# A change to a kernel

A Trainium2 kernel in raw Bass. Each change is traced through the code before it is run; then its result is given, and at the end why.

## The inputs

From the reference program:

~~~python
D_MODEL = 1024
BATCH = 1
SEQ = 512
DEPTH = 1
LRU_WIDTH = 512
LRU_BLOCKS = 8
LRU_BLOCK_DIM = LRU_WIDTH // LRU_BLOCKS
LRU_CONV = 4
LRU_C = 8.0
N_HEADS = 8
HEAD_DIM = 64
ATT_WIDTH = N_HEADS * HEAD_DIM
MIX_WIDTH = LRU_WIDTH + ATT_WIDTH
IN_WIDTH = 2 * LRU_WIDTH + 3 * ATT_WIDTH
MOBA_BLOCK = 256
MOBA_TOPK = 3
Q_CHUNK = 32
D_FF = 3072
FFN_CONV = 3
PLE_DIM = 256
EPS = 1e-6
NEG = -1e30
kernel_name = "hymba_rglru_moba_convffn_ple"
_drawn_inputs = setup_inputs
def setup_inputs(seed: int = 0) -> dict:
    key = jax.random.key(seed)
    ks = jax.random.split(key, 24)
    f32 = jnp.float32
    def nrm(k, shape, scale):
        return jax.random.normal(k, shape, f32) * scale
    def gain(k, shape):
        return 1.0 + 0.05 * jax.random.normal(k, shape, f32)
    u = jax.random.uniform(ks[9], (DEPTH, LRU_WIDTH), f32, 0.9, 0.999)
    a0 = u ** (1.0 / LRU_C)
    lru_lambda = jnp.log(a0) - jnp.log1p(-a0)
    return {
        "x": nrm(ks[0], (BATCH, SEQ, D_MODEL), 1.0),
        "p": nrm(ks[1], (DEPTH, BATCH, SEQ, PLE_DIM), 1.0),
        "ln_mix": gain(ks[2], (DEPTH, D_MODEL)),
        "w_in": nrm(ks[3], (DEPTH, D_MODEL, IN_WIDTH), D_MODEL ** -0.5),
        "conv_w": nrm(ks[4], (DEPTH, LRU_CONV, LRU_WIDTH), LRU_CONV ** -0.5),
        "conv_b": nrm(ks[5], (DEPTH, LRU_WIDTH), 0.01),
        "gate_a_w": nrm(ks[6], (DEPTH, LRU_BLOCKS, LRU_BLOCK_DIM, LRU_BLOCK_DIM), LRU_BLOCK_DIM ** -0.5),
        "gate_a_b": nrm(ks[7], (DEPTH, LRU_WIDTH), 0.01),
        "gate_x_w": nrm(ks[8], (DEPTH, LRU_BLOCKS, LRU_BLOCK_DIM, LRU_BLOCK_DIM), LRU_BLOCK_DIM ** -0.5),
        "gate_x_b": nrm(ks[10], (DEPTH, LRU_WIDTH), 0.01),
        "lru_lambda": lru_lambda,
        "q_gain": gain(ks[11], (DEPTH, HEAD_DIM)),
        "k_gain": gain(ks[12], (DEPTH, HEAD_DIM)),
        "w_out": nrm(ks[13], (DEPTH, MIX_WIDTH, D_MODEL), MIX_WIDTH ** -0.5),
        "ln_ffn": gain(ks[14], (DEPTH, D_MODEL)),
        "w_up": nrm(ks[15], (DEPTH, D_MODEL, 2 * D_FF), D_MODEL ** -0.5),
        "ffn_conv_w": nrm(ks[16], (DEPTH, FFN_CONV, D_FF), FFN_CONV ** -0.5),
        "ffn_conv_b": nrm(ks[17], (DEPTH, D_FF), 0.01),
        "w_down": nrm(ks[18], (DEPTH, D_FF, D_MODEL), D_FF ** -0.5),
        "ln_ple": gain(ks[19], (DEPTH, D_MODEL)),
        "w_ple_gate": nrm(ks[20], (DEPTH, D_MODEL, D_MODEL), D_MODEL ** -0.5),
        "w_ple_proj": nrm(ks[21], (DEPTH, PLE_DIM, D_MODEL), PLE_DIM ** -0.5),
    }
def setup_inputs(seed=0):
    import zlib
    import numpy as np
    out = dict(_drawn_inputs(seed))
    spreads = {}
    factors = {'gate_a_b': 64.0,
     'gate_x_b': 60.922,
     'q_gain': 6.474,
     'k_gain': 7.162,
     'ffn_conv_b': 8.0,
     'ln_ple': 7.356,
     'conv_b': 2.798}
    for name, (base, spread) in spreads.items():
        noise = np.random.default_rng([zlib.crc32(name.encode()), seed]).standard_normal(out[name].shape)
        drawn = base * np.exp(spread * noise) if base else spread * noise
        out[name] = __import__('jax').numpy.asarray(drawn.astype(out[name].dtype))
    for name, factor in factors.items():
        out[name] = (out[name] * factor).astype(out[name].dtype)
    return out
~~~

## The kernel

This version passes the check below. Parts that the changes do not touch are left out, as marked.

~~~python
from contextlib import ExitStack
import concourse.bass as bass
from concourse import mybir
F32 = mybir.dt.float32
F32R = mybir.dt.float32r
I32 = mybir.dt.int32
ALU = mybir.AluOpType
ACT = mybir.ActivationFunctionType
AX = mybir.AxisListType
P = 128
T = 512
TT = T // P
# ... lines 13 to 15 left out
LT = LRU // P
# ... lines 17 to 20 left out
FT = FF // P
# ... lines 22 to 26 left out
KB = 1024
# ... lines 28 to 34 left out
C_UP = C_OA + 4
PHASES = 3
PH_CHUNKS = 2 * FT // PHASES + KD
PH_PAIRS = FT // PHASES // 2
C_PP = C_UP + PHASES * PH_CHUNKS
# ... lines 40 to 42 left out
V_LN_MIX, V_CONV_W, V_CONV_B, V_BA, V_BX, V_LAM = 0, 8, 24, 28, 32, 40
V_LN_FFN, V_LN_PLE, V_QG, V_KG, NA = 44, 52, 60, 61, 62
V_FCW, V_FCB, NB = NA, NA + 3 * FT, 4 * FT
# ... lines 46 to 73 left out
HALF = T // 2
# ... lines 75 to 79 left out
def down_index(c):
    ph, i = divmod(c - C_UP, PH_CHUNKS)
    return ph * KD + i - 16 if 0 <= ph < PHASES and i >= 16 else None
def whole_count(c):
    if c < C_UP:
        return c - (RING - 1)
    return c - (RING - 1) - KD * min((c - C_UP) // PH_CHUNKS, PHASES)
def slope(h):
    return 2.0 ** (-8.0 * (h + 1) / HEADS)
def build(nc, x, x_t, p_t, lead_in, weights, vectors, gates, out):
    with ExitStack() as ctx:
# ... lines 91 to 94 left out
        def sem(name):
            return ctx.enter_context(nc.semaphore(name))
# ... lines 97 to 102 left out
        BIG = 96 * KB
# ... lines 104 to 125 left out
        ahi = at("ahi", [P, PH_PAIRS, 7, HALF], BIG, F32R)
        alo = at("alo", [P, PH_PAIRS, 7, HALF], BIG + 28 * KB, F32R)
# ... lines 128 to 137 left out
        ts = at("ts", [P, 5, HALF], 207 * KB)
# ... lines 139 to 187 left out
        wg_ok = sem("wg_ok")
        ident_ok, dist_ok, pool_step = sem("ident_ok"), sem("dist_ok"), sem("pool_step")
        sp_step, sp_ok = sem("sp_step"), sem("sp_ok")
        exp_lam, exp_ok_lru, row_sq = sem("exp_lam"), sem("exp_ok_lru"), sem("row_sq")
        u_hi, u_lo = sem("u_hi"), sem("u_lo")
        ss_step, ms_ok, std_ok, rstd_ok = sem("ss_step"), sem("ms_ok"), sem("std_ok"), sem("rstd_ok")
        ones_ok, rstd_split, acc_split = sem("ones_ok"), sem("rstd_split"), sem("acc_split")
        diag_ok, bc_done, rbc_ok = sem("diag_ok"), sem("bc_done"), sem("rbc_ok")
        lx_ok = sem("lx_ok")
        xs_ok, tap_ok, conv_step, gs_ok, gelu_ok = (sem(n) for n in ("xs_ok", "tap_ok", "conv_step", "gs_ok", "gelu_ok"))
        gw_hi, gw_lo, xc_hi, xc_lo = sem("gw_hi"), sem("gw_lo"), sem("xc_hi"), sem("xc_lo")
        gates_done, r_ok, i_ok, tanh_ok, sqrt_ok = (sem(n) for n in ("gates_done", "r_ok", "i_ok", "tanh_ok", "sqrt_ok"))
        den_ok, lru_step, y_ok, y_hi, y_lo = (sem(n) for n in ("den_ok", "lru_step", "y_ok", "y_hi", "y_lo"))
        sq_ok, red_ok, qk_step, qk_ms, qk_std, qk_norm_ok = (
            sem(n) for n in ("sq_ok", "red_ok", "qk_step", "qk_ms", "qk_std", "qk_norm_ok"))
        qk_t, qkT_hi, qkT_lo = sem("qk_t"), sem("qkT_hi"), sem("qkT_lo")
        q_out, q_low, q_up = sem("q_out"), sem("q_low"), sem("q_up")
        k_out = [sem(f"k_out{p}") for p in range(1, PAIRS)]
        k_two = [sem(f"k_two{p}") for p in range(1, PAIRS)]
        low_ok = sem("low_ok")
        v_rows, s_mid, v_hi, v_lo, qg_ok = sem("v_rows"), sem("s_mid"), sem("v_hi"), sem("v_lo"), sem("qg_ok")
        s_done, logit_ok, exp_ok, rinv_ok, prob_ok, top_ok = (
            sem(n) for n in ("s_done", "logit_ok", "exp_ok", "rinv_ok", "prob_ok", "top_ok"))
        pt_done, prT_hi, prT_lo, pv_done = (sem(n) for n in ("pt_done", "prT_hi", "prT_lo", "pv_done"))
        pv_moved, att_ok, att_hi, att_lo = (sem(n) for n in ("pv_moved", "att_ok", "att_hi", "att_lo"))
        half_done = sem("half_done")
        part_ok = sem("part_ok")
        res_add = sem("res_add")
# ... lines 216 to 221 stand in the diff
        last_done, left_out = sem("last_done"), sem("left_out")
        gate_ok, sig_ok, mul_ok, fin_ok, out_done = (sem(n) for n in ("gate_ok", "sig_ok", "mul_ok", "fin_ok", "out_done"))
        block = ctx.enter_context(nc.Block())
        @block.sync
        def _(sp):
            def load(c, s):
                if isinstance(c, int) and c < 2 * RING:
                    sp.wait_ge(half_lo, 2 * (c - RING) + 3)
                elif isinstance(c, int) and down_index(c - RING) is not None:
                    sp.wait_ge(d_lo, 2 * (down_index(c - RING) + 1))
                    sp.wait_ge(w_sum, 2 * (down_index(c - RING) + 1))
                elif isinstance(c, int):
                    sp.wait_ge(w_lo, whole_count(c - RING))
                else:
                    sp.wait_ge(w_lo, c - (2 * RING - 1))
                sp.dma_start(raw[s][:, :], weights[bass.ds(c * P, P), :]).then_inc(raw_in[s], 16)
            def load_slab(k):
                sp.dma_start(res[:, k, :], x_t[:, k, :]).then_inc(slab_in[k], 16)
            def load_x(j):
                sp.dma_start(xtok[:, j, :], x[j * P:(j + 1) * P, :]).then_inc(x_in[j], 16)
            def load_half(k):
                half_cols = slice((k % 2) * LRU, (k % 2 + 1) * LRU)
                sp.dma_start(raw[k // 2][:, half_cols], weights[(k // 2) * P:(k // 2 + 1) * P, half_cols]).then_inc(half_in[k], 16)
            load_slab(0)
            sp.dma_start(raw[0][:, 2 * P:LRU], weights[0:P, 2 * P:LRU]).then_inc(half_in[KD], 16)
            load_slab(1)
            load_half(1)
            load_slab(2)
            load_half(2)
            sp.dma_start(vec[:, :], vectors[:, :]).then_inc(vec_in, 16)
# ... lines 252 to 266 left out
            sp.dma_start(gw[:, :, :], gates[:, :, :]).then_inc(gw_in, 16)
            for m in range(1, LT):
                load(C_GL + m, m)
            with sp.Fori(2, C_OL // RING) as i:
# ... lines 271 to 275 left out
            sp.wait_ge(qkT_lo, PAIRS)
            for p in range(1, PAIRS):
                sp.dma_start(q_spare[p][upper, :].bitcast(F32), qT[0][lower, p, :].bitcast(F32)).then_inc(q_out, 16)
            sp.wait_ge(q_out, 16 * (PAIRS - 1))
            for p in range(1, PAIRS):
                sp.dma_start(qT[0][lower, p, :].bitcast(F32), qT[1][upper, p, :].bitcast(F32)).then_inc(q_low, 16)
            load(C_OL + 3, (C_OL + 3) % RING)
            sp.wait_ge(q_low, 16 * (PAIRS - 1))
            for p in range(1, PAIRS):
                sp.dma_start(qT[1][upper, p, :].bitcast(F32), q_spare[p][upper, :].bitcast(F32)).then_inc(q_up, 16)
            load(C_OA, C_OA % RING)
            sp.wait_ge(q_up, 16 * (PAIRS - 1))
            def key_out(p):
                sp.wait_ge(qkT_lo, PAIRS + p + 1)
                for half in (upper, lower):
                    sp.dma_start(k_more[p][half, :, :].bitcast(F32), kT[p][lower, :, :].bitcast(F32)).then_inc(k_out[p - 1], 16)
            def key_twice(p):
                sp.wait_ge(k_out[p - 1], 32)
                sp.dma_start(kT[p][lower, :, :].bitcast(F32), kT[p][upper, :, :].bitcast(F32)).then_inc(k_two[p - 1], 16)
            key_out(1)
            key_out(2)
            key_twice(1)
            load(C_OA + 1, (C_OA + 1) % RING)
            key_out(3)
            key_twice(2)
            load(C_OA + 2, (C_OA + 2) % RING)
            key_twice(3)
            load(C_OA + 3, (C_OA + 3) % RING)
# ... lines 304 to 310 stand in the diff
                sp.dma_start(out[:, m, :], fin[:, m, :]).then_inc(out_done, 16)
            sp.wait_ge(fin_ok, KD)
            sp.dma_start(out[:, KD - 1, T // 2:T], fin[:, KD - 1, T // 2:T]).then_inc(out_done, 16)
            sp.wait_ge(out_done, 16 * (KD + 1))
        @block.gpsimd
        def _(pool):
            nc.gpsimd.memset(ones[:, :], 1.0).then_inc(ident_ok, 1)
            nc.gpsimd.memset(ident[:, :], 0.0).then_inc(pool_step, 1)
            pool.wait_ge(pool_step, 1)
            nc.gpsimd.affine_select(out=ident[:, :], in_=ident[:, :], compare_op=ALU.not_equal, fill=1.0, base=0,
                                    pattern=[[-1, P]], channel_multiplier=1).then_inc(ident_ok, 1)
            nc.gpsimd.iota(iota[:, :], pattern=[[1, T]], base=-(T - P), channel_multiplier=-1).then_inc(pool_step, 1)
            pool.wait_ge(pool_step, 2)
            nc.gpsimd.tensor_copy(dist[:, :], iota[:, :]).then_inc(pool_step, 1)
            pool.wait_ge(pool_step, 3)
            nc.gpsimd.affine_select(out=dist[:, :], in_=dist[:, :], compare_op=ALU.is_ge, fill=NEG, base=T - P,
                                    pattern=[[-1, T]], channel_multiplier=1).then_inc(dist_ok, 1)
            def lo_part(c, s):
                pool.wait_ge(w_hi, whole_count(c) if isinstance(c, int) else c - (RING - 1))
                nc.gpsimd.tensor_tensor(wlo[s][:, 0:CW // 2], raw[s][:, 0:CW // 2], whi[s][:, 0:CW // 2].bitcast(F32), ALU.subtract)
                nc.gpsimd.tensor_tensor(wlo[s][:, CW // 2:CW], raw[s][:, CW // 2:CW], whi[s][:, CW // 2:CW].bitcast(F32),
                                        ALU.subtract).then_inc(w_lo, 1)
            for n in range(KD + 1):
                k = max(n - 1, 0)
                w = slice(n * 2 * P if n else P, (n + 1) * 2 * P) if n < 2 else slice((k % 2) * LRU, (k % 2 + 1) * LRU)
                pool.wait_ge(half_hi, n + 1)
                nc.gpsimd.tensor_tensor(wlo[k // 2][:, w], raw[k // 2][:, w] if n else lead[:, KD + P:KD + 2 * P],
                                        whi[k // 2][:, w].bitcast(F32), ALU.subtract).then_inc(half_lo, 1)
# ... lines 339 to 353 left out
                nc.gpsimd.tensor_copy(whi[s][:, :], raw[s][:, :]).then_inc(w_hi, 1)
                lo_part(c, s)
            pool.wait_ge(prob_ok, 4)
            both_parts(C_OA, 0)
            pool.wait_ge(prob_ok, 6)
            both_parts(C_OA + 1, 1)
            att_split(0)
            pool.wait_ge(prob_ok, 10)
            both_parts(C_OA + 2, 2)
            att_split(1)
            pool.wait_ge(prob_ok, 14)
            both_parts(C_OA + 3, 3)
            att_split(2)
            def first_sum(n):
                c = down_chunk(n)
                s, quarter = c % RING, raw[c % RING][:, :].rearrange("p (b w) -> p b w", w=HALF)
                pool.wait_ge(raw_in[s], 16 * (c // RING))
                if n >= RING:
                    pool.wait_ge(x_low[n % RING], 16 * (n // RING))
                nc.gpsimd.tensor_tensor(ws[n % RING][:, 4, :], quarter[:, 2, :], quarter[:, 3, :], ALU.add).then_inc(s1_ok, 1)
            def down_low(n):
                s = down_chunk(n) % RING
                pool.wait_ge(d_hi, 4 * n + 1)
                nc.gpsimd.tensor_tensor(wlo[s][:, 0:CW // 2], raw[s][:, CW // 2:CW], whi[s][:, 0:CW // 2].bitcast(F32),
                                        ALU.subtract).then_inc(d_lo, 1)
                pool.wait_ge(d_hi, 4 * n + 2)
                nc.gpsimd.tensor_tensor(wlo[s][:, CW // 2:CW], ws[n % RING][:, 0:2, :].rearrange("p b w -> p (b w)"),
# ... lines 381 to 388 stand in the diff
                    lo_part(c, c % RING)
                for i in range(KD):
                    if i < KD - 1:
                        first_sum(KD * ph + i + 1)
                    down_low(KD * ph + i)
            for c in range(C_PP, N_CHUNKS):
                lo_part(c, c % RING)
            left = slice(0, T // 2)
            pool.wait_ge(mul_ok, KD)
            nc.gpsimd.tensor_tensor(fin[:, KD - 1, left], sg[:, KD - 1, left], res[:, KD - 1, left], ALU.add).then_inc(left_out, 1)
        @block.scalar
        def _(act):
            act.dma_start(lead[:, :], lead_in[:, :]).then_inc(half_in[0], 16)
            def hi_part(c, s, use_done=True):
                act.wait_ge(raw_in[s], (c - s) * (16 // RING) if not isinstance(c, int) else 16 * (c // RING))
                if use_done:
                    act.wait_ge(chunk_done, c - (RING - 1))
                nc.scalar.activation(whi[s][:, :], raw[s][:, :], ACT.Copy).then_inc(w_hi, 1)
            def square_x(j):
                act.wait_ge(x_in[j], 16)
                if j:
                    act.wait_ge(row_sq, j - 1)
                nc.scalar.activation(junk[0][:, :], xtok[:, j, :], ACT.Square, accum_out=ss1[:, j:j + 1]).then_inc(row_sq, 1)
            def norm_x(c):
                act.wait_ge(slab_in[c], 16)
                nc.scalar.activation(uhi[:, c, :], res[:, c, :], ACT.Copy,
                                     scale=lead[:, c:c + 1]).then_inc(u_hi, 1)
            def hi_half(k):
                h = slice((k % 2) * LRU, (k % 2 + 1) * LRU)
                act.wait_ge(half_in[k], 16)
                nc.scalar.activation(whi[k // 2][:, h], raw[k // 2][:, h], ACT.Copy).then_inc(half_hi, 1)
            act.wait_ge(ident_ok, 1)
            nc.scalar.activation(ones_r[:, :], ones[:, :], ACT.Copy).then_inc(ones_ok, 1)
            act.wait_ge(half_in[0], 16)
            norm_x(0)
            act.wait_ge(half_hi, 2)
            for k in range(1, KD):
                norm_x(k)
                hi_half(k)
                if k == 4:
                    act.wait_ge(sp_step, 1)
                    nc.scalar.activation(e4, az4, ACT.Exp, scale=-1.0).then_inc(exp_lam, 1)
# ... lines 431 to 438 left out
            for j in range(TT):
                nc.scalar.activation(diag_hi[:, j * P:(j + 1) * P], ident[:, :], ACT.Copy,
                                     scale=rstd_hi[:, j:j + 1].bitcast(F32)).then_inc(diag_ok, 1)
            for j in range(TT):
                nc.scalar.activation(diag_lo[:, j * P:(j + 1) * P], ident[:, :], ACT.Copy, scale=rstd_lo[:, j:j + 1]).then_inc(diag_ok, 1)
            hi_part(5, 1)
            hi_part(6, 2)
            def tap(m):
                act.wait_ge(xs_ok, m + 1)
                nc.scalar.activation(bank[m][:, :], lq[:, m, :], ACT.Identity,
                                     bias=vec[:, V_CONV_B + m:V_CONV_B + m + 1],
                                     scale=vec[:, V_CONV_W + 3 * LT + m:V_CONV_W + 3 * LT + m + 1]).then_inc(tap_ok, 1)
            def keep_conv(m):
                act.wait_ge(conv_step, 3 * (m + 1))
                if m < 2:
                    nc.scalar.activation(xchi[:, m, :], bank[m][:, :], ACT.Copy).then_inc(xc_hi, 1)
                nc.scalar.activation(lx[:, m, :], bank[m][:, :], ACT.Copy).then_inc(lx_ok, 1)
            def hi_conv(m):
                act.wait_ge(lx_ok, m + 1)
                act.wait_ge(gates_done, 2)
                nc.scalar.activation(xchi[:, m % 2, :], lx[:, m, :], ACT.Copy).then_inc(xc_hi, 1)
# ... lines 460 to 464 left out
            nc.scalar.activation(gwhi[:, :, :], gw[:, :, :], ACT.Copy).then_inc(gw_hi, 1)
# ... lines 466 to 479 left out
            for m in range(LT):
                act.wait_ge(gates_done, m + 1)
                b = 4 + 2 * (m % 2)
                for e in range(2):
                    r = slice(DH * e, DH * (e + 1))
                    nc.scalar.activation(lt[r, m, :], bank[b + e][r, :], ACT.Tanh, bias=hb12[r, m:m + 1], scale=0.5).then_inc(r_ok, 1)
                for e in range(2):
                    r, of = slice(DH * e, DH * (e + 1)), slice(DH * (1 - e), DH * (2 - e))
                    nc.scalar.activation(li[r, m, :], bank[b + e][of, :], ACT.Tanh,
                                         bias=hb12[of, LT + 2 * m + e:LT + 2 * m + e + 1], scale=0.5).then_inc(i_ok, 1)
# ... lines 490 to 494 left out
                nc.scalar.activation(lq[:, m, :], lt[:, m, :], ACT.Exp, bias=spe4[:, m:m + 1], scale=spe4[:, m:m + 1]).then_inc(exp_ok_lru, 1)
                act.wait_ge(exp_ok_lru, m + 1)
                nc.scalar.activation(lt[:, m, :], lt[:, m, :], ACT.Tanh, bias=sp4[:, m:m + 1], scale=sp4[:, m:m + 1]).then_inc(tanh_ok, 1)
                hi_part(12 + m, m)
            def qk_squares(w):
                act.wait_ge(rstd_ok, 1)
                act.wait_ge(chunk_done, C_Q + 4 * (w + 1))
                for j in range(TT):
                    if w:
                        act.wait_ge(red_ok, j + 1)
                    nc.scalar.activation(tmp[:, j, :], bank[4 * w + j][:, :], ACT.Square, scale=rstd1[:, j:j + 1]).then_inc(sq_ok, 1)
# ... lines 506 to 508 left out
            def qk_turned(w):
                if w == 0:
                    act.wait_ge(qg_ok, HEADS)
                for r in range(PAIRS):
                    act.wait_ge(qk_t, PAIRS * w + r + 1)
                    gain = qg4[:, r:r + 1] if w == 0 else vec[:, V_KG:V_KG + 1]
                    nc.scalar.activation(kT[r][:, 0, :] if w else qT[0][:, r, :], bank[4 * w + r][:, :], ACT.Copy, scale=gain).then_inc(qkT_hi, 1)
            qk_squares(0)
            for m in range(LT):
                act.wait_ge(den_ok, m + 1)
                nc.scalar.activation(lt[:, m, :], lt[:, m, :], ACT.Sqrt, scale=0.25).then_inc(sqrt_ok, 1)
# ... lines 520 to 527 left out
            for m in range(LT):
                act.wait_ge(y_ok, m + 1)
                nc.scalar.activation(mixhi[:, m, :], lq[:, m, :], ACT.Copy).then_inc(y_hi, 1)
# ... lines 531 to 535 left out
            nc.scalar.activation(e4, az4, ACT.Exp, scale=-1.0)
            def exps(st, some=slice(0, 4)):
                for n, (e, i, _, _) in list(enumerate(parts(st)))[some]:
                    v = prob[(2 * (st // 2) + e) % 4][:, S_OFF[i]:S_OFF[i] + (i + 1) * P]
                    act.wait_ge(logit_ok, parts_upto(st) + n + 1)
                    nc.scalar.activation(v, v, ACT.Exp, bias=sm[:, st % 2, n:n + 1], scale=-1.0,
                                         accum_out=sm[:, st % 2, 10 + n:11 + n]).then_inc(exp_ok, 1)
            def top_scale(st):
                act.wait_ge(rinv_ok, st + 1)
                for n, (e, i, _, _) in enumerate(parts(st)):
                    if i >= TT - 2:
                        v = prob[(2 * (st // 2) + e) % 4][:, S_OFF[i]:S_OFF[i] + (i + 1) * P]
                        nc.scalar.activation(v, v, ACT.Copy, scale=sm[:, st % 2, 15 + n:16 + n]).then_inc(top_ok, 1)
            for n, j in enumerate(V_ORDER):
# ... lines 550 to 553 left out
                nc.scalar.activation(vs[:, j, :, 0:DH], bank[j][:, :].rearrange("p (h d) -> p h d", d=DH), ACT.Copy,
                                     scale=rstd1[:, j:j + 1]).then_inc(v_hi, 1)
            hi_part(23, 3)
            def move_values(h):
# ... lines 558 to 561 left out
                nc.scalar.activation(tmp[to:to + DH, 2, :], bank[PV_BANK][of:of + DH, :], ACT.Copy).then_inc(pv_moved, 1)
            def hi_att(pair):
                act.wait_ge(att_ok, 2 * pair + 2)
                nc.scalar.activation(mixhi[:, LT + pair, :], tmp[:, 3, :], ACT.Copy).then_inc(att_hi, 1)
# ... lines 566 to 569 left out
            for h in range(HEADS):
                for part, (c0, b, w, _) in enumerate(TURNED):
# ... lines 572 to 574 left out
                    nc.scalar.activation(prThi[h % 2][:, c0:c0 + w], bank[b][:, 0:w], ACT.Copy).then_inc(prT_hi, 1)
# ... lines 576 to 587 left out
            def norm_hi(m):
                act.wait_ge(res_add, m + 1)
                nc.scalar.activation(uhi[:, m, :], res[:, m, :], ACT.Copy,
                                     scale=vec[:, m + V_LN_FFN:m + V_LN_FFN + 1]).then_inc(u_hi, 1)
            def square(m):
                if m >= 4:
                    act.wait_ge(acc_ok, m - 3)
                nc.scalar.activation(tmp[:, m % 4, :], res[:, m, :], ACT.Square).then_inc(sqr, 1)
            for s in range(4):
                norm_hi(2 * s)
                norm_hi(2 * s + 1)
                hi_part(C_UP + s, s)
                if s < 2:
                    square(2 * s)
                    square(2 * s + 1)
            for m in range(4, KD):
                square(m)
            hi_part(C_UP + RING, 0)
            hi_part(C_UP + RING + 1, 1)
            hi_part(C_UP + RING + 2, 2)
            act.wait_ge(ms_ok, 2)
            nc.scalar.activation(rbc[:, :], rbc[:, :], ACT.Sqrt).then_inc(std_ok, 1)
            def tap_up(f):
                act.wait_ge(g_out, f + 1)
                nc.scalar.activation(ytile[f % 4], up_bank(f, 0), ACT.Identity, bias=0.0,
                                     scale=vec[:, f + V_FCW + 2 * FT:f + V_FCW + 2 * FT + 1]).then_inc(f_tap, 1)
            def gelu_up(f):
                act.wait_ge(f_conv, f * 2 + 2)
                nc.scalar.activation(ytile[f % 4], ytile[f % 4], ACT.Gelu_apprx_tanh,
                                     bias=vec[:, f + V_FCB:f + V_FCB + 1]).then_inc(f_gelu, 1)
            def act_pair(pair):
                act.wait_ge(f_prod, 2 * pair + 2)
                act.wait_ge(chunk_done, C_UP + pair // PH_PAIRS * PH_CHUNKS)
# ... lines 621 to 626 stand in the diff
                act.wait_ge(raw_in[s], 16 * (c // RING))
                act.wait_ge(chunk_done, c - (RING - 1))
                nc.scalar.activation(whi[s][:, 0:CW // 2], raw[s][:, CW // 2:CW], ACT.Copy).then_inc(d_hi, 1)
                act.wait_ge(w_sum, 2 * n + 1)
                nc.scalar.activation(whi[s][:, CW // 2:CW], sums[:, 0:2 * HALF], ACT.Copy).then_inc(d_hi, 1)
                act.wait_ge(w_sum, 2 * n + 2)
                act.wait_ge(s1_ok, n + 1)
                nc.scalar.activation(xhi[s][:, :], sums[:, 2 * HALF:5 * HALF], ACT.Copy).then_inc(d_hi, 1)
                act.wait_ge(d_hi, 4 * n + 3)
                nc.scalar.activation(xlo[s][:, :], xhi[s][:, :].bitcast(F32), ACT.Copy, scale=-1.0).then_inc(d_hi, 1)
            def high(c):
                if down_index(c) is None:
                    hi_part(c, c % RING)
                else:
                    down_high(down_index(c))
            def norm_ple(j):
                act.wait_ge(d_step, 6 * (4 * (PHASES - 1) + j + 1))
                for m in (2 * j, 2 * j + 1):
                    nc.scalar.activation(uhi[:, m, :], res[:, m, :], ACT.Copy,
                                         scale=vec[:, V_LN_PLE + m:V_LN_PLE + m + 1]).then_inc(u_hi, 1)
                    act.wait_ge(acc_ok, KD + m - 1)
                    nc.scalar.activation(tmp[:, 2 + m % 2, :], res[:, m, :], ACT.Square).then_inc(sqr, 1)
            for ph in range(PHASES):
                for p in range(PH_PAIRS):
                    pair = ph * PH_PAIRS + p
                    f, c = 2 * pair, up_chunk(2 * pair, 0)
                    tap_up(f)
# ... lines 654 to 664 left out
                for i in range(KD):
                    high(down_chunk(ph * KD + i) + RING)
                    if ph == PHASES - 1:
                        if i == 3:
                            norm_ple(0)
                        elif i == 4:
                            norm_ple(1)
                        elif i == 5:
                            act.wait_ge(p_in, 16)
                            act.wait_ge(x_low[0], 16 * 2 * PHASES)
                            act.wait_ge(d_lo, 2 * (PHASES * KD - 3))
                            for k in range(2):
                                nc.scalar.activation(pThi[:, k, :], ptok[:, k, :], ACT.Copy).then_inc(p_hi, 1)
                        elif i == 6:
                            norm_ple(2)
                        elif i == 7:
                            norm_ple(3)
            def keep_pp(t):
# ... lines 683 to 686 left out
                nc.scalar.activation(pp[:, t, :], mbank[t][:, :], ACT.Copy).then_inc(pp_ok, 1)
# ... lines 688 to 704 left out
        def _(dve):
# ... lines 706 to 723 left out
            V.tensor_tensor_reduce(junk[1][:, :], xtok[:, 1, :], xtok[:, 1, :], 1.0, 0.0, ALU.mult, ALU.add,
# ... lines 725 to 727 left out
            V.tensor_scalar(ss1, ss1, 1.0 / D, EPS, ALU.mult, ALU.add).then_inc(ms_ok, 1)
# ... lines 729 to 740 left out
            step(V.tensor_scalar(w4, e4, 2.0, None, ALU.add))
# ... lines 742 to 745 left out
            for k in range(15, 1, -2):
                step(V.scalar_tensor_tensor(h4, h4, 1.0 / k, q4, ALU.add, ALU.mult))
            step(V.scalar_tensor_tensor(h4, h4, 1.0, s4, ALU.add, ALU.mult))
            step(V.tensor_scalar(z4, lam4, -1.0, 0.0, ALU.mult, ALU.max))
            step(V.scalar_tensor_tensor(z4, h4, 2.0, z4, ALU.mult, ALU.add))
# ... lines 751 to 755 left out
            def conv(m):
                dve.wait_ge(tap_ok, m + 1)
                for k in range(1, 4):
                    w = V_CONV_W + (3 - k) * LT + m
                    V.scalar_tensor_tensor(bank[m][:, k:T], lq[:, m, 0:T - k], vec[:, w:w + 1], bank[m][:, k:T],
                                           ALU.mult, ALU.add).then_inc(conv_step, 1)
# ... lines 762 to 797 left out
            def den(m):
                dve.wait_ge(i_ok, 2 * m + 2)
                dve.wait_ge(lx_ok, m + 1)
                lru_next(V.scalar_tensor_tensor(li[:, m, :], li[:, m, :], 1.0, lx[:, m, :], ALU.add, ALU.mult))
                dve.wait_ge(tanh_ok, m + 1)
                V.scalar_tensor_tensor(lx[:, m, :], lq[:, m, :], 1.0, lt[:, m, :], ALU.add, ALU.mult).then_inc(den_ok, 1)
                dve.wait_ge(den_ok, m + 1)
                lru_next(V.tensor_scalar(lx[:, m, :], lx[:, m, :], -1.0, 1.0, ALU.mult, ALU.add))
            def scan(m):
                dve.wait_ge(sqrt_ok, m + 1)
                lru_next(V.scalar_tensor_tensor(lt[:, m, :], lq[:, m, :], 1.0, lt[:, m, :], ALU.add, ALU.mult))
                lru_next(V.memset(lt[:, m, 0:1], 0.5))
                lru_next(V.tensor_tensor(li[:, m, :], li[:, m, :], lt[:, m, :], ALU.mult))
                lru_next(V.tensor_tensor_scan(lt[:, m, :], lx[:, m, :], li[:, m, :], 0.0, ALU.mult, ALU.add))
# ... lines 812 to 816 left out
            def qk_sums(w):
                for j in range(TT):
                    dve.wait_ge(sq_ok, TT * w + j + 1)
                    V.tensor_reduce(ssq[:, w, j * HEADS:(j + 1) * HEADS], tmp[:, j, :].rearrange("p (h d) -> p h d", d=DH),
                                    AX.X, ALU.add).then_inc(red_ok, 1)
                dve.wait_ge(red_ok, TT * (w + 1))
                V.tensor_scalar(ssq[:, w, :], ssq[:, w, :], 1.0 / DH, EPS, ALU.mult, ALU.add).then_inc(qk_ms, 1)
# ... lines 824 to 862 left out
            def logits(st):
# ... lines 864 to 871 left out
                for n, (e, i, b, c0) in enumerate(parts(st)):
# ... lines 873 to 876 left out
                    if p and i == 0:
                        V.tensor_tensor(v, bank[b][:, P:2 * P], far, ALU.add).then_inc(low_ok, 1)
                        dve.wait_ge(low_ok, st - 1)
                        far = v
                    V.tensor_tensor_reduce(v, bank[b][:, c0:c0 + w], far, -slope(2 * p + e), -3.0 * NEG, ALU.add, ALU.min,
# ... lines 882 to 892 left out
            def add_lru(m):
# ... lines 894 to 897 left out
                V.tensor_tensor(res[:, m, :], res[:, m, :], bank[FILL_BANK[m]][:, :], ALU.add).then_inc(part_ok, 1)
# ... lines 899 to 917 left out
            def add_values(h):
# ... lines 919 to 922 left out
                V.tensor_tensor(tmp[r, 3, :], bank[PV_BANK][r, :], tmp[r, 2, :], ALU.add).then_inc(att_ok, 1)
# ... lines 924 to 938 left out
            def add_square(m):
# ... lines 940 to 942 left out
                else:
                    dve.wait_ge(acc_ok, m)
                    V.tensor_tensor(acc[:, :], acc[:, :], tmp[:, m % 4, :], ALU.add).then_inc(acc_ok, 1)
            dve.wait_ge(part_ok, KD)
            for s in range(4):
                dve.wait_ge(chunk_done, C_OA + s + 1)
                for m in (2 * s, 2 * s + 1):
                    V.tensor_tensor(res[:, m, :], res[:, m, :], bank[OA_BANK[m]][:, :], ALU.add).then_inc(res_add, 1)
# ... lines 951 to 956 left out
                dve.wait_ge(acc_ok, n * KD)
                V.tensor_copy(acc_hi[:, :], acc[:, :]).then_inc(acc_split, 1)
                dve.wait_ge(acc_split, 2 * n - 1)
                V.tensor_tensor(acc_lo[:, :], acc[:, :], acc_hi[:, :].bitcast(F32), ALU.subtract).then_inc(acc_split, 1)
            split_sum(1)
            dve.wait_ge(sos_done, 1)
            V.tensor_scalar(rbc[:, :], mbank[7][:, :], 1.0 / D, EPS, ALU.mult, ALU.add).then_inc(ms_ok, 1)
            dve.wait_ge(std_ok, 2)
            V.reciprocal(rbc[:, :], rbc[:, :]).then_inc(rbc_ok, 1)
            dve.wait_ge(rbc_ok, 2)
            def up_gate(f):
                dve.wait_ge(chunk_done, up_chunk(f, 0) + 1)
                V.tensor_tensor(up_bank(f, 0), up_bank(f, 0), rbc[:, :], ALU.mult).then_inc(g_out, 1)
            def up_conv(f):
                g, y = up_bank(f, 0), ytile[f % 4]
                dve.wait_ge(f_tap, f + 1)
                for k in range(1, 3):
                    w = f + V_FCW + (2 - k) * FT
                    V.scalar_tensor_tensor(y[:, k:T], g[:, 0:T - k], vec[:, w:w + 1], y[:, k:T], ALU.mult, ALU.add).then_inc(f_conv, 1)
                    dve.wait_ge(f_conv, f * 2 + k)
            def up_value(f):
                dve.wait_ge(chunk_done, up_chunk(f, 1) + 1)
                V.tensor_tensor(up_bank(f, 1), up_bank(f, 1), rbc[:, :], ALU.mult).then_inc(v_out, 1)
            def up_product(f):
                dve.wait_ge(v_out, f + 1)
                dve.wait_ge(f_gelu, f + 1)
                V.tensor_tensor(ytile[f % 4], up_bank(f, 1), ytile[f % 4], ALU.mult).then_inc(f_prod, 1)
# ... lines 984 to 991 stand in the diff
            def low_plain(pair):
                dve.wait_ge(act_hi, 2 * pair + 1)
                V.tensor_tensor(alo[:, pair % PH_PAIRS, 0:2, :], yquad[pair % 2][:, 0:4:3, :], ahi[:, pair % PH_PAIRS, 0:2, :].bitcast(F32),
                                ALU.subtract).then_inc(act_lo, 1)
            def low_sums(pair):
                dve.wait_ge(act_hi, 2 * pair + 2)
                dve.wait_ge(t_ok, 3 * (pair + 1))
                V.tensor_tensor(alo[:, pair % PH_PAIRS, 2:7, :], ts[:, :, :], ahi[:, pair % PH_PAIRS, 2:7, :].bitcast(F32),
                                ALU.subtract).then_inc(act_lo, 1)
            def weight_sums_1(n):
                c = down_chunk(n)
                s, quarter = c % RING, raw[c % RING][:, :].rearrange("p (b w) -> p b w", w=HALF)
                dve.wait_ge(raw_in[s], 16 * (c // RING))
                if n >= RING:
                    dve.wait_ge(d_lo, 2 * (n - RING + 1))
                    dve.wait_ge(x_low[n % RING], 16 * (n // RING))
                V.tensor_tensor(ws[n % RING][:, 0:2, :], quarter[:, 0:2, :], quarter[:, 2:4, :], ALU.subtract).then_inc(w_sum, 1)
            def weight_sums_2(n):
                quarter = raw[down_chunk(n) % RING][:, :].rearrange("p (b w) -> p b w", w=HALF)
                V.tensor_tensor(ws[n % RING][:, 2:4, :], quarter[:, 0:2, :], quarter[:, 3:1:-1, :], ALU.add).then_inc(w_sum, 1)
            def combine(n):
                j = n % 4
                r = res[:, 2 * j:2 * j + 2, :].rearrange("p m (h w) -> p (m h) w", w=HALF)
                b0, b1, b2, b3 = SETS[j % 2]
                dve.wait_ge(chunk_done, down_chunk(n // 4 * KD + DOWN.index((j, 1))) + 1)
                def add(k, at_, src, op):
                    if k >= 2:
                        dve.wait_ge(d_step, 6 * n + k)
                    return V.tensor_tensor(r[:, at_, :], r[:, at_, :], src, op).then_inc(d_step, 1)
                def both(b, half):
                    return cell[:, 2 * b + half, :].unsqueeze(1).to_broadcast([P, 2, HALF])
                corners = slice(0, 4, 3)
                add(0, slice(1, 3), cell[:, 2 * b0 + 1:2 * b1 + 1:2 * (b1 - b0) - 1, :], ALU.add)
                add(1, corners, both(b3, 0), ALU.add)
                add(2, slice(0, 3, 2), both(b1, 1), ALU.subtract)
                add(3, slice(1, 4, 2), cell[:, 2 * b0:2 * b0 + 2, :], ALU.add)
                add(4, corners, cell[:, 2 * b2:2 * b2 + 2, :], ALU.add)
                add(5, corners, cell[:, 2 * b0:2 * b1 + 1:2 * (b1 - b0), :], ALU.subtract)
            def finish_ple(j):
                for m in (2 * j, 2 * j + 1):
                    dve.wait_ge(u_hi, 2 * KD + m + 1)
                    V.scalar_tensor_tensor(ulo[:, m, :], res[:, m, :], vec[:, V_LN_PLE + m:V_LN_PLE + m + 1],
                                           uhi[:, m, :].bitcast(F32), ALU.mult, ALU.subtract).then_inc(u_lo, 1)
                    dve.wait_ge(sqr, KD + m + 1)
                    dve.wait_ge(acc_ok, KD + m)
                    V.tensor_tensor(acc[:, :], acc[:, :], tmp[:, 2 + m % 2, :], ALU.add).then_inc(acc_ok, 1)
            dve.wait_ge(acc_ok, KD)
            for ph in range(PHASES):
                n0 = ph * KD
                for p in range(PH_PAIRS):
                    pair = ph * PH_PAIRS + p
# ... lines 1043 to 1050 stand in the diff
                    if p >= 2:
                        weight_sums_1(n0 + 2 * p - 4)
                        weight_sums_2(n0 + 2 * p - 4)
                    up_gate(f + 1)
                    up_conv(f + 1)
                    if p >= 2:
                        weight_sums_1(n0 + 2 * p - 3)
                        weight_sums_2(n0 + 2 * p - 3)
                    up_value(f + 1)
                    up_product(f + 1)
                    pair_sums(pair)
                    low_plain(pair)
                weight_sums_1(n0 + 4)
                low_sums(pair)
                weight_sums_2(n0 + 4)
                if ph == PHASES - 1:
                    V.memset(acc[:, :], 0.0).then_inc(lru_step, 1)
                    dve.wait_ge(lru_step, n_step[0] + 1)
                weight_sums_1(n0 + 5)
                weight_sums_2(n0 + 5)
                combine(4 * ph)
                weight_sums_1(n0 + 6)
                weight_sums_2(n0 + 6)
                combine(4 * ph + 1)
                weight_sums_1(n0 + 7)
                weight_sums_2(n0 + 7)
                if ph < PHASES - 1:
                    combine(4 * ph + 2)
                    combine(4 * ph + 3)
            finish_ple(0)
            combine(4 * ph + 2)
            dve.wait_ge(x_low[1], 16 * 2 * PHASES)
# ... lines 1083 to 1086 left out
            combine(4 * ph + 3)
# ... lines 1088 to 1091 left out
            V.tensor_scalar(rbc[:, :], mbank[7][:, :], 1.0 / D, EPS, ALU.mult, ALU.add).then_inc(ms_ok, 1)
# ... lines 1093 to 1097 left out
            def finish(n, m, c, projected):
# ... lines 1099 to 1101 left out
                V.tensor_tensor(fin[:, m, c], sg[:, m, c], res[:, m, c], ALU.add).then_inc(fin_ok, 1)
# ... lines 1103 to 1122 left out
        def _(pe):
            mm = nc.tensor.matmul
            def three(o, ahi, alo, bhi, blo, start, stop, shared=False):
                mm(o, ahi, bhi, start=start, stop=False, skip_group_check=shared)
                mm(o, ahi, blo, start=False, stop=False, skip_group_check=shared)
                return mm(o, alo, bhi, start=False, stop=stop, skip_group_check=shared)
# ... lines 1129 to 1138 left out
            def tokens(c, s, o, vhi, vlo, k0, start, stop, rows=None, between=None):
                pe.wait_ge(w_lo, c - (RING - 1))
                for j in range(TT):
# ... lines 1142 to 1147 left out
                    elif rows:
# ... lines 1149 to 1252 left out
            def scores(st):
# ... lines 1254 to 1257 left out
                elif st:
                    return stacked_scores(st)
                for half, term, i, b, c0 in score_order():
# ... lines 1261 to 1271 left out
                    elif i in (1, 3) and term == 2:
# ... lines 1273 to 1300 left out
            def out_lru(h):
# ... lines 1302 to 1306 left out
                elif h == 1:
                    pe.wait_ge(v_lo, TT)
                elif h == 2:
# ... lines 1310 to 1336 left out
            for h in range(HEADS):
# ... lines 1338 to 1342 left out
                elif h == 5:
                    out_att(0, (0, 1))
                    out_att(1, (0,))
                elif h == 6:
# ... lines 1347 to 1373 left out
                         before=channel_sum if s == 3 else None)
            for s in range(4):
                if s == 3:
                    pe.wait_ge(ms_ok, 2)
                channels(C_UP + 4 + s, s, mbank[4 + s][:, :], uhi, ulo, 0, KD, True, True)
            def up_pair(pair):
                ph, p = divmod(pair, PH_PAIRS)
                for t in range(2):
                    for half in range(2):
                        f = 2 * pair + t
                        c = up_chunk(f, half)
                        if p >= 2:
                            pe.wait_ge(*((f_conv, 2 * f - 6), (f_prod, f - 3))[half])
                        elif t == 0 and half == 0:
                            pe.wait_ge(d_step, 6 * (4 * (ph - 1) + 3 + p))
                        channels(c, c % RING, mbank[4 * (p % 2) + 2 * t + half][:, :], uhi, ulo, 0, KD, True, True)
            def down(n):
                ph, i = divmod(n, KD)
                j, h = DOWN[i]
                s = down_chunk(n) % RING
                if h == 0 and j < 2:
                    pe.wait_ge(f_conv, 16 * ph + 12 + 4 * j)
                    pe.wait_ge(f_prod, 8 * ph + 6 + 2 * j)
                elif h == 0:
                    pe.wait_ge(d_step, 6 * (4 * ph + j - 1))
                b0, b1, b2, b3 = SETS[j % 2]
                products = ((2 * b2, whi, wlo, 3, T7), (2 * b2 + 1, whi, wlo, 2, T6), (2 * b0 + 1, whi, wlo, 0, T3),
# ... lines 1401 to 1407 stand in the diff
                        pe.wait_ge(x_low[s], 16 * (n // RING + 1))
                    for k in range(2):
                        w = slice((q % 4) * HALF + k * P, (q % 4) * HALF + (k + 1) * P)
                        first = h == 0 and at_ // 2 not in begun
                        begun.add(at_ // 2)
                        last = three(cell[:, at_, :], high[s][:, w], low[s][:, w], ahi[:, 2 * h + k, x, :], alo[:, 2 * h + k, x, :],
                                     first, h == 1 and k == 1, True)
                last.then_inc(chunk_done, 1)
            for pair in range(2, PH_PAIRS):
                up_pair(pair)
            for ph in range(PHASES):
                for n in range(KD * ph, KD * (ph + 1)):
                    down(n)
                if ph < PHASES - 1:
                    for pair in range(PH_PAIRS * (ph + 1), PH_PAIRS * (ph + 2)):
                        up_pair(pair)
            def project(s, t, o, c):
                for k in range(2):
                    w = slice(k * T + t * P, k * T + (t + 1) * P)
                    last = three(o, whi[s][:, w], wlo[s][:, w], pThi[:, k, c], pTlo[:, k, c], k == 0, k == 1)
                return last
            pe.wait_ge(p_lo, 2)
            pe.wait_ge(d_step, 6 * (4 * PHASES - 1))
            pe.wait_ge(w_lo, whole_count(C_PP))
            for t in range(TT):
                last = project(C_PP % RING, t, mbank[t][:, :], slice(0, T))
                last.then_inc(pp_done if t < TT - 1 else chunk_done, 1)
            def gate_first(k):
# ... lines 1436 to 1441 left out
            for m in range(KD - 1):
                if m < TT:
                    pe.wait_ge(pp_ok, m + 1)
                else:
                    pe.wait_ge(d_step, 24 * PHASES)
# ... lines 1447 to 1458 left out
def kernel(**inputs):
# ... lines 1460 to 1473 left out
    for ph in range(PHASES):
        chunks += [chunk(w_up, 0, KD, half * FF + f * P, P) for f in range(8 * ph, 8 * (ph + 1)) for half in range(2)]
        for j, h in DOWN:
            quarters = w_down.reshape(PHASES, 2, 2, 2, P, D // HALF, 2, P)[ph, h, :, :, :, j]
# ... lines 1478 to 1489 left out
        pair = (a["gate_a_w"][b], a["gate_x_w"][b])
# ... lines 1491 to 1503 left out
~~~

## The check

Each version is built for the chip and then run in the instruction-level simulator with its race detector on. The run must end, and the outputs must be finite and agree with the reference within bounds. A version can fail by a data race, a semaphore race, a deadlock, NaN or inf, wrong values, a read of memory that it has not written, or a refusal by the build. The simulator fills memory that was never written with NaN and refuses most reads of bytes that still belong to an earlier tile. The race detector takes semaphore waits and drains, with what follows from them, as order. Queue order serves between TensorE's matmuls and transposes, except in the row-tile case below; on another engine it does not order a compute instruction's write after an earlier compute instruction's read, whatever the distance. It also counts as data races, when nothing orders them, two engines on one PSUM bank and 32-partition quadrant, reads included; two matmuls from different row tiles of one tiling mode into one bank and quadrant; and two Pool instructions in which different Q7 cores both read or both write the same 16 partitions, the cores being counted from each operand's start partition. A wait on an engine's compute instruction covers its earlier compute instructions. Most reads of SBUF or PSUM bytes last written under another tensor's name are refused, padding included.

## Change 1, to the kernel above

~~~diff
--- before.py
+++ after.py
@@ -216,6 +216,7 @@
         sqr, acc_ok, sos_done = sem("sqr"), sem("acc_ok"), sem("sos_done")
         g_out, f_tap, f_conv, f_gelu, v_out, f_prod, t_ok, act_hi, act_lo = (
             sem(n) for n in ("g_out", "f_tap", "f_conv", "f_gelu", "v_out", "f_prod", "t_ok", "act_hi", "act_lo"))
+        t_neg, t_low = sem("t_neg"), sem("t_low")
         w_sum, s1_ok, d_hi, d_lo, d_step = (sem(n) for n in ("w_sum", "s1_ok", "d_hi", "d_lo", "d_step"))
         x_low = [sem(f"x_low{s}") for s in range(RING)]
         p_hi, p_lo, pp_done, pp_ok = (sem(n) for n in ("p_hi", "p_lo", "pp_done", "pp_ok"))
@@ -304,7 +305,7 @@
             for c in range(C_UP, N_CHUNKS):
                 load(c, c % RING)
                 if c == C_PP + 1:
-                    sp.wait_ge(act_lo, 2 * PHASES * PH_PAIRS)
+                    sp.wait_ge(act_lo, 5 * PHASES)
                     sp.dma_start(ptok[:, :, :], p_t[:, :, :]).then_inc(p_in, 16)
             for m in range(KD - 1):
                 sp.wait_ge(fin_ok, m + 1)
@@ -381,8 +382,14 @@
                                         whi[s][:, CW // 2:CW].bitcast(F32), ALU.subtract).then_inc(d_lo, 1)
                 pool.wait_ge(d_hi, 4 * n + 4)
                 pool.dma_start(xlo[s][:, :], ws[n % RING][:, 2:5, :].rearrange("p b w -> p (b w)"), accum_op=ALU.add).then_inc(x_low[s], 16)
+            def act_low(pair):
+                n = pair - pair // PH_PAIRS
+                pool.wait_ge(t_neg, n + 1)
+                pool.dma_start(alo[:, pair % PH_PAIRS, 2:7, :], ts[:, :, :], accum_op=ALU.add).then_inc(t_low, 16)
             for ph in range(PHASES):
                 for i in range(16):
+                    if i % 4 == 1 and i > 1:
+                        act_low(ph * PH_PAIRS + i // 4 - 1)
                     if i == 14:
                         first_sum(KD * ph)
                     c = C_UP + ph * PH_CHUNKS + i
@@ -621,6 +628,10 @@
                 nc.scalar.activation(ahi[:, pair % PH_PAIRS, 0:2, :], yquad[pair % 2][:, 0:4:3, :], ACT.Copy).then_inc(act_hi, 1)
                 act.wait_ge(t_ok, 3 * (pair + 1))
                 nc.scalar.activation(ahi[:, pair % PH_PAIRS, 2:7, :], ts[:, :, :], ACT.Copy).then_inc(act_hi, 1)
+                if pair % PH_PAIRS < PH_PAIRS - 1:
+                    act.wait_ge(act_hi, 2 * pair + 2)
+                    nc.scalar.activation(alo[:, pair % PH_PAIRS, 2:7, :], ahi[:, pair % PH_PAIRS, 2:7, :].bitcast(F32), ACT.Copy,
+                                         scale=-1.0).then_inc(t_neg, 1)
             def down_high(n):
                 c = down_chunk(n)
                 s, sums = c % RING, ws[n % RING][:, :, :].rearrange("p b w -> p (b w)")
@@ -984,8 +995,10 @@
             def pair_sums(pair):
                 yq = yquad[pair % 2]
                 dve.wait_ge(f_prod, 2 * pair + 2)
-                if pair:
-                    dve.wait_ge(act_lo, 2 * pair)
+                if pair % PH_PAIRS:
+                    dve.wait_ge(t_low, 16 * (pair - pair // PH_PAIRS))
+                elif pair:
+                    dve.wait_ge(act_lo, 5 * pair // PH_PAIRS)
                 V.tensor_tensor(ts[:, 0:2, :], yq[:, 0:4:2, :], yq[:, 1:4:2, :], ALU.add).then_inc(t_ok, 1)
                 V.tensor_tensor(ts[:, 2:4, :], yq[:, 0:2, :], yq[:, 2:4, :], ALU.subtract).then_inc(t_ok, 1)
                 V.tensor_tensor(ts[:, 4, :], yq[:, 0, :], yq[:, 3, :], ALU.add).then_inc(t_ok, 1)
@@ -1043,8 +1056,6 @@
                     f = 2 * pair
                     last = p == PH_PAIRS - 1
                     up_gate(f)
-                    if p:
-                        low_sums(pair - 1)
                     up_conv(f)
                     up_value(f)
                     up_product(f)
@@ -1401,7 +1412,8 @@
                             (2 * b1 + 1, whi, wlo, 1, T4), (2 * b0, xhi, xlo, 5, B22), (2 * b1, xhi, xlo, 4, B11),
                             (2 * b3, xhi, xlo, 6, T1))
                 pe.wait_ge(d_lo, 2 * (n + 1))
-                pe.wait_ge(act_lo, 2 * (PH_PAIRS * ph + 2 * h + 2))
+                pe.wait_ge(act_lo, 5 * ph + (2, 5)[h])
+                pe.wait_ge(t_low, 16 * (3 * ph + 2 + h))
                 begun = set()
                 for at_, high, low, q, x in products:
                     if q == 5:
~~~

### Trace

1. Hunks in order.
 - Two new semaphores, `t_neg` and `t_low`.
 - SP: the wait before the `ptok` load becomes `act_lo >= 5 * PHASES`.
 - Pool: new `act_low(pair)`, an accumulating DMA of `ts` into `alo[:, pair % PH_PAIRS, 2:7, :]`, called at i = 5, 9, 13 ahead of `lo_part`.
 - ACT: `act_pair` also writes `-ahi` into `alo[..., 2:7, :]` and increments `t_neg`, for all but a phase's last pair.
 - DVE: `pair_sums` waits `t_low`, or `act_lo` at a phase start.
 - DVE: `low_sums(pair - 1)` leaves the pair loop.
 - PE: `down` waits `act_lo >= 5 * ph + (2, 5)[h]` and `t_low >= 16 * (3 * ph + 2 + h)`.

2. Constants. FT = 3072 / 128 = 24, KD = 8, PH_CHUNKS = 16 + 8 = 24, PH_PAIRS = 4. RING is on a left-out line, but `half_lo, 2 * (c - RING) + 3` must reach the KD + 1 = 9 half increments at c = 2 * RING - 1, so 2 * (RING - 1) + 3 = 9 and RING = 4. Below, chunk numbers are relative to C_UP: pair p of a phase uses chunks 4p to 4p+3, and down chunk n is 16 + n in phase 0.

3. `act_lo` counts. Per phase there are four `low_plain` increments and one `low_sums` after the pair loop, so five. At phase 1, `5 * pair // PH_PAIRS` with pair 4 is 5; with pair 8 it is 10. PE at h = 0 needs 5ph + 2 (the plain parts of pairs 0 and 1), at h = 1 5ph + 5. SP's 15 is the total. These close.

4. `t_neg` and `t_low` counts. `n = pair - pair // PH_PAIRS` gives 0, 1, 2 for pairs 0 to 2 and 3, 4, 5 for pairs 4 to 6; `t_neg >= n + 1` matches one increment per non-last pair. `pair_sums(5)` waits 16 * 4 = 64, the DMAs of pairs 0, 1, 2, 4. Could two DMAs in flight fill one count? DMA n+1 needs `t_neg` from a pair whose `pair_sums` waited for DMA n in full, or, across a phase, comes after `pair_sums(3)` waited 48. Only one is in flight, so the Trainium skill's warning on its DMA page about two transfers sharing one semaphore does not apply.

5. Data order on `alo` and `ts`. ACT waits `act_hi >= 2 * pair + 2` on its own `ahi` write before reading it, then writes `-ahi`; the DMA adds `ts` after `t_neg`. So the result is `ts - ahi`, and the destination is written under its own name before the accumulate reads it. Reuse of an `alo` slot in the next phase is behind `chunk_done, C_UP + pair // PH_PAIRS * PH_CHUNKS`, which covers PE's reads. The next `ts` write waits for `t_low`, which comes after ACT's read and the DMA's read. The add is issued from Pool, which the Trainium skill's DMA page requires for accumulation. These close.

6. Can the Pool wait at i = 5 hold back what it waits for? `act_low(0)` needs `t_neg >= 1`, hence `f_prod >= 2`, hence chunks 0 to 3 on PE. Pool has done `lo_part` for 0 to 4 by then. DVE's pair 0 has no weight sums (`if p >= 2`). The place of `act_pair` in ACT's loop is on left-out lines 654 to 664; nothing printed closes a cycle here. At i = 9, pair 1 likewise needs chunks up to 7 and no weight sums.

7. At i = 13 the call is `act_low(2)`, made before `lo_part` of chunk 13:
 `pool.wait_ge(t_neg, n + 1)` with n = 2, so `t_neg >= 3`.
 The third `t_neg` comes from `act_pair(2)`, whose first printed line is `act.wait_ge(f_prod, 2 * pair + 2)`, that is 6. It also needs `t_ok >= 9`, from `pair_sums(2)`. The sixth `f_prod` is `up_product(5)`, and `pair_sums(2)` follows it on DVE.

8. What precedes these on DVE in pair p = 2? After `up_conv(f + 1)` stands
 `if p >= 2: weight_sums_1(n0 + 2 * p - 3)`, that is `weight_sums_1(1)`.
 Only then come `up_value(5)`, `up_product(5)` and `pair_sums(2)`. `weight_sums_1(1)` takes `c = down_chunk(1)`, relative chunk 17, and does `dve.wait_ge(raw_in[s], 16 * (c // RING))`. Each slot gets 16 per loaded chunk from c = 4 on, so a count of 16 * (c // 4) requires chunk 17's own load; chunk 13's load leaves the semaphore 16 short.

9. When is chunk 17 loaded? SP runs `load(c, c % RING)` in order. For chunk 17, `c - RING` is chunk 13, an up chunk, so `down_index` gives None (13 < 16) and the branch is
 `sp.wait_ge(w_lo, whole_count(c - RING))`.
 In phase 0 `whole_count(c) = c - 3`, and the whole chunks begin at c = 4, so the threshold is the count reached exactly by chunk 13's `lo_part`. The printed `w_lo` increment is the one at the end of `lo_part`, on Pool, and PE's and SP's other thresholds agree with one per whole chunk.

10. Could that `lo_part` run earlier? Pool's loop body at i = 13 issues `act_low(2)` first and reaches `lo_part` of chunk 13 only after its `wait_ge(t_neg, 3)`. Pool is one instruction stream, so the wait blocks it. The cycle is:
 Pool waits for `t_neg` 3 → ACT's `act_pair(2)` waits for `f_prod` 6 → DVE stands in `weight_sums_1(1)` waiting for `raw_in` of chunk 17 → SP stands in `load` of chunk 17 waiting for `w_lo` of chunk 13 → Pool.

11. Does any link have another source? `weight_sums_1(0)` is harmless: chunk 16's load needs `lo_part(12)`, which Pool completes before i = 13. `t_neg` has one producer, and its counts for pairs 0 and 1 give only 2. Wherever ACT puts `act_pair(2)`, it cannot pass its `f_prod` wait. In the version before the change Pool had no wait on DVE's pair work at i = 13, so `lo_part(13)` went ahead and the cycle was absent.

12. Remaining place: removal of `low_sums` from the pair loop. Its `act_hi` wait and `act_lo` increment went together, and the last pair's call after the loop remains, with `ts` still holding that pair's sums. The PE `t_low` thresholds 32 and 48 in phase 0 match three DMAs, but the third DMA is never issued.

13. Ranking. The counts, values and buffer reuse hold as far as the printed lines show; no earlier race or unwritten read was found. The four-way wait in phase 0, pair 2, is met on every schedule, before the first down product. The forecast is a deadlock.

Verdict before the run: it deadlocks (chance of passing: 3 in 100).

### Result

The version deadlocked.

~~~text
DeadlockException: Deadlock detected!
simulate(): machine quiescent with 43 timeline(s) still parked — deadlock:
  core 0 I-1546: parked on SemWait { wait: SyncWait { sync_type: semaphore, id: 224, ant_name: Some("f_prod"), wait_mode: sem_ge_imm, wait_value: Some(6), wait_reg: None }, receive_overhead_ns: 4 }
  core 0 I-2741: parked on SemWait { wait: SyncWait { sync_type: semaphore, id: 109, ant_name: Some("raw_in1"), wait_mode: sem_ge_imm, wait_value: Some(176), wait_reg: None }, receive_overhead_ns: 7 }
  core 0 I-310: parked on SemWait { wait: SyncWait { sync_type: semaphore, id: 113, ant_name: Some("w_lo"), wait_mode: sem_ge_imm, wait_value: Some(38), wait_reg: None }, receive_overhead_ns: 0 }
  core 0 I-4891: parked on SemWait { wait: SyncWait { sync_type: semaphore, id: 113, ant_name: Some("w_lo"), wait_mode: sem_ge_imm, wait_value: Some(38), wait_reg: None }, receive_overhead_ns: 29 }
[cut]
~~~

## Trying a fix

Step 10 found this cycle: `f_prod` 6 is `act_pair(2)`, `raw_in1` 176 is `weight_sums_1(1)`, and `w_lo` 38 is chunk 13's missing low part. The cut message shows no `t_neg` wait. The repair must issue `lo_part` of chunk 13 before `act_low(2)`, in every phase.

~~~diff
--- before.py
+++ after.py
@@ -389,10 +389,10 @@
             for ph in range(PHASES):
                 for i in range(16):
-                    if i % 4 == 1 and i > 1:
-                        act_low(ph * PH_PAIRS + i // 4 - 1)
                     if i == 14:
                         first_sum(KD * ph)
                     c = C_UP + ph * PH_CHUNKS + i
                     lo_part(c, c % RING)
+                    if i % 4 == 1 and i > 1:
+                        act_low(ph * PH_PAIRS + i // 4 - 1)
                 for i in range(KD):
                     if i < KD - 1:
~~~

With `lo_part` of chunk 13 first, SP can load chunk 17, so DVE passes `weight_sums_1(1)` and reaches `pair_sums(2)`; ACT can then supply `t_neg` 3. Chunks 18 and 19 are needed only in pair 3, after `act_low(2)` is released. Every count stays as it was. The risks are the left-out ACT order and a race or value fault behind the deadlock, since no down product has yet used the accumulated `alo`; passing is likely. Chance of passing: 86 in 100.

The patched version passed the check.

The run confirms that the cycle is gone and that no fault hid behind it in the simulator; the patched version was not run on a chip. The patch cures the fault and keeps the whole change. The calls for pairs 0 and 1 now also stand behind one more `lo_part`, which no run showed to be needed. "needed only in pair 3" is too narrow: `down` uses chunks 18 and 19 afterwards. "must" in the try is too strong: moving `weight_sums_1(n0 + 2 * p - 3)` and `weight_sums_2(n0 + 2 * p - 3)` together behind `pair_sums(pair)` would also open the printed cycle (not run). They must move together, because `weight_sums_2` reads the chunk with no `raw_in` wait of its own.

## Why change 1 failed

The deciding rule is from the code: each stream stops at its own wait, so work behind that wait cannot supply what it waits for. Before the change, `low_sums(pair - 1)` stood on DVE, and Pool had no wait of its own on the pair sums ahead of `lo_part` of chunk 13. The Trainium skill's hang page names unsatisfiable semaphore waits as a cause of hangs, so a chip would hang too (not run).

The trace in hindsight. The forecast was right. Steps 7 to 10 decided it, and they hold. Step 6 left the place of `act_pair` open, on left-out lines; step 11 rightly noted that its `f_prod` wait binds wherever it stands. Step 2 derived RING = 4 from `half_lo` because its line is left out; the message's numbers agree with it. The passing run of the patched version also supports the counts in steps 3 and 4 and the buffer order in step 5, since the patch leaves those lines alone.

To carry over. When an in-order engine is given a new wait ahead of work it already did, follow that wait through the other engines' program order and the ring's reload wait, to see whether it needs the very work placed behind it.
